# A change to a kernel

A Trainium2 kernel in raw Bass. Each change is traced through the code before it is run; then its result is given, and at the end why.

## The inputs

From the reference program:

~~~python
D_MODEL = 1024
BATCH = 1
SEQ = 1024
DEPTH = 1
ATTN_HEADS = 8
HEAD_DIM = 64
KV_GROUPS = 2
HEADS_PER_GROUP = ATTN_HEADS // KV_GROUPS
ATTN_DIM = ATTN_HEADS * HEAD_DIM
KV_DIM = KV_GROUPS * HEAD_DIM
N_NSA_BRANCHES = 3
CMP_BLOCK = 32
CMP_STRIDE = 16
CMP_HIDDEN = 2 * HEAD_DIM
SLC_BLOCK = 64
N_SELECT = 16
WINDOW = 512
Q_BLOCK = 64
FORCE_BONUS = 1000.0
RWKV_HEADS = 8
RWKV_HEAD_DIM = 64
RWKV_DIM = RWKV_HEADS * RWKV_HEAD_DIM
W_LORA = 64
A_LORA = 64
G_LORA = 128
RWKV_MIX_DIM = 3 * RWKV_DIM + W_LORA + A_LORA + G_LORA
N_BRANCHES = 2
D_FF = 4 * D_MODEL
NSA_DIM = ATTN_DIM + 6 * KV_DIM + N_NSA_BRANCHES * ATTN_HEADS
PROJ_DIM = NSA_DIM + RWKV_MIX_DIM + N_BRANCHES * D_MODEL
RMS_EPS = 1e-6
GN_EPS = 64e-5
NEG_INF = -1e30
kernel_name = "nsa_rwkv7_gated_hybrid"
_drawn_inputs = setup_inputs
def setup_inputs(seed: int = 0) -> dict:
    key = jax.random.key(seed)
    ks = jax.random.split(key, 32)
    f32 = jnp.float32
    nrm = lambda k, shape, s: jax.random.normal(k, shape, f32) * s
    L = DEPTH
    ramp = jnp.arange(RWKV_DIM, dtype=f32) / (RWKV_DIM - 1)
    return {
        "x": nrm(ks[0], (BATCH, SEQ, D_MODEL), 1.0),
        "mix_norm": 1.0 + nrm(ks[1], (L, D_MODEL), 0.02),
        "w_in": nrm(ks[2], (L, D_MODEL, PROJ_DIM), D_MODEL ** -0.5),
        "q_gain": 1.0 + nrm(ks[3], (L, HEAD_DIM), 0.02),
        "k_gain": 1.0 + nrm(ks[4], (L, N_NSA_BRANCHES, HEAD_DIM), 0.02),
        "cmp_pos": nrm(ks[5], (L, 2, CMP_BLOCK, HEAD_DIM), 0.1),
        "cmp_w1": nrm(ks[6], (L, 2, CMP_BLOCK * HEAD_DIM, CMP_HIDDEN), (CMP_BLOCK * HEAD_DIM) ** -0.5),
        "cmp_w2": nrm(ks[7], (L, 2, CMP_HIDDEN, HEAD_DIM), CMP_HIDDEN ** -0.5),
        "w_attn_branch": nrm(ks[8], (L, ATTN_DIM, D_MODEL), ATTN_DIM ** -0.5),
        "tok_mix": jax.random.uniform(ks[9], (L, RWKV_MIX_DIM), f32),
        "w0": -6.0 + 5.0 * ramp ** 0.9 + nrm(ks[10], (L, RWKV_DIM), 0.1),
        "w_lora_up": nrm(ks[11], (L, W_LORA, RWKV_DIM), 0.5 * W_LORA ** -0.5),
        "a0": nrm(ks[12], (L, RWKV_DIM), 0.1),
        "a_lora_up": nrm(ks[13], (L, A_LORA, RWKV_DIM), A_LORA ** -0.5),
        "g_lora_up": nrm(ks[14], (L, G_LORA, RWKV_DIM), G_LORA ** -0.5),
        "k_k": 0.85 + nrm(ks[15], (L, RWKV_DIM), 0.02),
        "k_a": 1.0 + nrm(ks[16], (L, RWKV_DIM), 0.02),
        "r_k": nrm(ks[17], (L, RWKV_HEADS, RWKV_HEAD_DIM), 0.1),
        "ln_x_w": 1.0 + nrm(ks[18], (L, RWKV_DIM), 0.02),
        "ln_x_b": nrm(ks[19], (L, RWKV_DIM), 0.02),
        "w_rwkv_branch": nrm(ks[20], (L, RWKV_DIM, D_MODEL), RWKV_DIM ** -0.5),
        "w_out": nrm(ks[21], (L, D_MODEL, D_MODEL), D_MODEL ** -0.5),
        "ffn_norm": 1.0 + nrm(ks[22], (L, D_MODEL), 0.02),
        "w_ffn_up": nrm(ks[23], (L, D_MODEL, D_FF), D_MODEL ** -0.5),
        "w_ffn_down": nrm(ks[24], (L, D_FF, D_MODEL), D_FF ** -0.5),
    }
def setup_inputs(seed=0):
    import zlib
    import numpy as np
    out = dict(_drawn_inputs(seed))
    spreads = {}
    factors = {'mix_norm': 4.429,
     'q_gain': 59.876,
     'k_gain': 64.0,
     'cmp_pos': 31.704,
     'w_lora_up': 17.775,
     'a0': 4.823,
     'k_k': 64.0,
     'k_a': 8.0,
     'ln_x_w': 64.0,
     'ln_x_b': 64.0,
     'ffn_norm': 25.672,
     'cmp_w1': 3.254,
     'cmp_w2': 2.743}
    for name, (base, spread) in spreads.items():
        noise = np.random.default_rng([zlib.crc32(name.encode()), seed]).standard_normal(out[name].shape)
        drawn = base * np.exp(spread * noise) if base else spread * noise
        out[name] = __import__('jax').numpy.asarray(drawn.astype(out[name].dtype))
    for name, factor in factors.items():
        out[name] = (out[name] * factor).astype(out[name].dtype)
    return out
~~~

## The kernel

This version passes the check below. Parts that the changes do not touch are left out, as marked.

~~~python
import numpy as np
import concourse.bass as bass
from concourse import mybir
from contextlib import ExitStack, contextmanager
F32 = mybir.dt.float32
BF16 = mybir.dt.bfloat16
F32R = mybir.dt.float32r
ALU = mybir.AluOpType
ACT = mybir.ActivationFunctionType
AX = mybir.AxisListType
P = 128
T = 1024
# ... lines 13 to 15 left out
NH = 8
HD = 64
PAIRS = NH // 2
NQT = T // P
WIN_TILES = 512 // P
NCMP = (T - 32) // 16 + 1
# ... lines 22 to 28 left out
TOKC = 280
# ... lines 30 to 77 left out
def cleared_semaphores(nc, prefix):
    made = {}
    def sem(name):
        if name not in made:
            made[name] = nc.alloc_semaphore(prefix + name)
        return made[name]
    yield sem
    nc.clear_and_free_semaphores(list(made.values()))
# ... lines 86 to 89 left out
    def at(self, off, *shape):
        n = int(np.prod(shape))
        ap = self.t[:, off:off + n]
        if len(shape) == 1:
            return ap
        names = "abcd"[:len(shape)]
        kw = {x: s for x, s in zip(names, shape)}
        return ap.rearrange("p (" + " ".join(names) + ") -> p " + " ".join(names), **kw)
# ... lines 98 to 102 left out
O_VT = 8 * 1024
WORK = 22528
def par(A, i, n=1):
    return A.at(O_PAR + i, n)
def cst(A, name):
    o, w = _c[name]
    return A.at(O_CST + o, w)
# ... lines 110 to 122 left out
def split_weights(pool, raw, W, loaded, rounded, split, product, begun, n_pairs):
    def pair(i):
        for s in range(2):
            pool.wait_ge(loaded[s], 16 * i + 16)
            if not isinstance(i, int):
                pool.wait_ge(product[s], 2 * i)
                pool.sem_inc(begun, 1)
            pool.tensor_copy(W[:, s, 0], raw[:, s]).then_inc(rounded[s], 1)
            pool.wait_ge(rounded[s], i + 1)
            if not isinstance(i, int):
                pool.sem_inc(begun, 1)
# ... lines 134 to 141 left out
        last = pe.matmul(out, W[:, s, 1, c, :], hi_of(x)[:, c, cols], start=False, stop=c == chunks - 1)
    return last
def slot_semaphores(sem):
    return [[sem(f"{n}{s}") for s in range(2)] for n in ("loaded", "rounded", "split", "product")] + [sem("poolbegun")]
HALVES = [slice(h * HALF, (h + 1) * HALF) for h in range(2)]
def load_and_norm(nc, A, PS, x_in, cst_in, par_in, X, SQ, U):
    RSTD = A.at(O_RSTD, 1024)
    with (nc.semaphore("n_const") as const_in, nc.semaphore("n_x0") as x0, nc.semaphore("n_x1") as x1,
          nc.semaphore("n_sq") as squared, nc.semaphore("n_scaled") as scaled, nc.semaphore("n_hi") as hi,
          nc.semaphore("n_sum") as summed, nc.semaphore("n_rms") as rms, nc.semaphore("n_rs") as rs,
          nc.Block() as block):
        @block.sync
        def _(sp):
            sp.dma_start(A.at(O_CST, NCST), cst_in).then_inc(const_in, 16)
            sp.dma_start(A.at(O_PAR, NPAR), par_in).then_inc(const_in, 16)
            for c in range(KC):
                if c >= 2:
                    sp.wait_ge((x0, x1)[c % 2], 16 * (c // 2))
                sp.dma_start(X[:, c, :], x_in[c * P:(c + 1) * P, :]).then_inc((x0, x1)[c % 2], 16)
        @block.scalar
        def _(act):
            for c in range(KC):
                act.wait_ge((x0, x1)[c % 2], 16 * (c // 2 + 1))
                if c >= 2:
                    act.wait_ge(summed, c - 1)
                act.activation(SQ[:, c % 2, :], X[:, c, :], ACT.Square).then_inc(squared, 1)
            act.wait_ge(summed, KC)
            act.activation(RSTD, PS[:, 0:2, :], ACT.Sqrt, scale=1.0 / D, bias=cst(A, "eps")).then_inc(rms, 1)
            for c in range(KC):
                act.wait_ge(scaled, c + 1)
                act.activation(hi_of(U)[:, c, :], X[:, c, :], ACT.Copy).then_inc(hi, 1)
        @block.tensor
        def _(pe):
            pe.wait_ge(const_in, 32)
            for c in range(KC):
# ... lines 177 to 180 left out
                last.then_inc(summed, 1)
        @block.vector
        def _(dve):
# ... lines 184 to 186 left out
            for c in range(KC + 1):
                if c < KC:
                    dve.scalar_tensor_tensor(X[:, c, :], X[:, c, :], par(A, MIXN + c), RSTD, ALU.mult,
                                             ALU.mult).then_inc(scaled, 1)
                if c >= 1:
                    dve.wait_ge(hi, c)
                    dve.tensor_tensor(lo_of(U)[:, c - 1, :], X[:, c - 1, :], hi_of(U)[:, c - 1, :].bitcast(F32),
                                      ALU.subtract)
def project(nc, A, PS, w_in, n_tiles, OUT, U, raw, W, tag, gates=None):
    n_pairs = n_tiles // 2
    with ExitStack() as ctx:
        sem = ctx.enter_context(cleared_semaphores(nc, tag + "_"))
        loaded, rounded, split, product, begun = slot_semaphores(sem)
# ... lines 200 to 227 left out
        def _(pe):
            with pe.Fori(0, n_pairs) as i:
                for s in range(2):
                    pe.wait_ge(split[s], i + 1)
                    for h in range(2):
                        pe.wait_ge(free[s][h], i + 1)
                        three_passes(pe, PS[:, 2 * s + h, :], W, s, U, HALVES[h]).then_inc(product[s], 1)
        @block.scalar
        def _(act):
            if not gates:
                for s in range(2):
                    act.sem_inc(free[s][0], 1)
                with act.Fori(0, n_pairs) as i:
                    for s in range(2):
                        act.wait_ge(product[s], 2 * i + 1)
                        act.activation(OUT[:, 2 * i + s, HALVES[0]], PS[:, 2 * s, :], ACT.Copy).then_inc(free[s][0], 1)
                return
            for s in range(2):
                for h in range(2):
                    act.sem_inc(free[s][h], 1)
            def pair(i):
                for s in range(2):
                    for h in range(2):
                        act.wait_ge(product[s], 2 * i + h + 1)
# ... lines 252 to 255 left out
                        act.sem_inc(free[s][h], 1)
# ... lines 257 to 260 left out
        def _(dve):
            if gates:
                return
            for s in range(2):
                dve.sem_inc(free[s][1], 1)
            with dve.Fori(0, n_pairs) as i:
                for s in range(2):
                    dve.wait_ge(product[s], 2 * i + 2)
                    dve.tensor_copy(OUT[:, 2 * i + s, HALVES[1]], PS[:, 2 * s + 1, :]).then_inc(free[s][1], 1)
def project_tokens(nc, A, PS, w_in, VT, U, RAW, W):
    with (nc.semaphore("t_loaded") as loaded, nc.semaphore("t_product") as product,
          nc.semaphore("t_out") as out, nc.semaphore("t_tanh") as tanh, nc.semaphore("t_hi") as hi,
          nc.semaphore("t_lo") as lo, nc.Block() as block):
# ... lines 274 to 277 left out
        def _(pe):
            pe.wait_ge(lo, 1)
            for t in range(NQT):
# ... lines 281 to 286 left out
                last.then_inc(product, 1)
        @block.vector
        def _(dve):
            dve.wait_ge(hi, 1)
            dve.tensor_tensor(W[:, 1], RAW, W[:, 0].bitcast(F32), ALU.subtract).then_inc(lo, 1)
            for t in range(NQT):
                dve.wait_ge(product, t + 1)
                dve.tensor_copy(VT[:, t, :], PS[:, t, 0:TOKC]).then_inc(out, 1)
            dve.wait_ge(tanh, 1)
            dve.tensor_scalar(VT[:, :, 256:TOKC], VT[:, :, 256:TOKC], 0.5, 0.5, ALU.mult, ALU.add)
        @block.scalar
        def _(act):
            act.wait_ge(loaded, 16)
            act.activation(W[:, 0], RAW, ACT.Copy).then_inc(hi, 1)
            act.wait_ge(out, NQT)
            act.activation(VT[:, :, 256:TOKC], VT[:, :, 256:TOKC], ACT.Tanh, scale=0.5).then_inc(tanh, 1)
def norm_heads(nc, A, WK, PS, NSA, KPAD):
    SQ = WK.at(4096, 2, HALF)
    R = WK.at(5120, 2, HALF)
    GAINS = A.at(O_SMALL, 3)
    units = [(i, h) for i in range(6) for h in range(2)]
    with (nc.semaphore("h_sq") as squared, nc.semaphore("h_sum") as summed, nc.semaphore("h_root") as root,
          nc.semaphore("h_inv") as inverse, nc.semaphore("h_done") as done, nc.semaphore("h_zero") as zero,
# ... lines 310 to 316 left out
        def _(act):
            def root_of(n):
                act.wait_ge(summed, n + 1)
                if n >= 2:
                    act.wait_ge(done, n - 1)
                act.activation(R[:, n % 2, :], PS[:, n % 2, :], ACT.Sqrt, scale=1.0 / HD,
                               bias=cst(A, "eps")).then_inc(root, 1)
            for n, (i, h) in enumerate(units):
                if n >= 2:
                    act.wait_ge(summed, n - 1)
                act.activation(SQ[:, n % 2, :], NSA[:, i, h * HALF:(h + 1) * HALF], ACT.Square).then_inc(squared, 1)
# ... lines 328 to 331 left out
        def _(pe):
            for n in range(len(units)):
# ... lines 334 to 336 left out
                pe.matmul(PS[:, n % 2, :], cst(A, "blockones"), SQ[:, n % 2, :],
                          start=True, stop=True).then_inc(summed, 1)
        @block.vector
        def _(dve):
            dve.tensor_scalar(GAINS[:, 0:1], par(A, QG), 0.125, None, ALU.mult).then_inc(zero, 1)
            dve.wait_ge(zero, 1)
            for n, (i, h) in enumerate(units):
                cols = slice(h * HALF, (h + 1) * HALF)
                dve.wait_ge(root, n + 1)
                dve.reciprocal(R[:, n % 2, :], R[:, n % 2, :]).then_inc(inverse, 1)
                dve.wait_ge(inverse, n + 1)
                if i < PAIRS:
                    dve.scalar_tensor_tensor(NSA[:, i, cols], NSA[:, i, cols], GAINS[:, 0:1], R[:, n % 2, :],
                                             ALU.mult, ALU.mult).then_inc(done, 1)
                else:
                    b = i - PAIRS
                    for g in range(2):
                        rows = slice(64 * g, 64 * g + 64)
                        last = dve.scalar_tensor_tensor(KPAD[rows, 2 * b + g, cols], NSA[rows, i, cols],
# ... lines 356 to 358 left out
def compress(nc, A, WK, PS, NSA, KPC, VC, w1_in, w2_in, pos_in):
    W1 = WK.at(4096, 2, 32, CMP_HID)
    KV = WK.at(4096 + 8192, 2, 2, 1024)
    POS = WK.at(4096 + 12288, 2, 32)
    W2 = WK.at(4096 + 12288 + 64, 2, HD)
    H = WK.at(4096 + 12288 + 192, 4, CMP_HID)
    Q = WK.at(4096 + 12288 + 704, 4, CMP_HID)
    HT = WK.at(4096 + 12288 + 1216, 4, NCMP)
    SQ = WK.at(4096 + 12288 + 1216 + 252, NCMP)
    KR = WK.at(4096 + 12288 + 1216 + 252 + 63, NCMP)
    with ExitStack() as ctx:
        sem = lambda n: ctx.enter_context(nc.semaphore("c_" + n))
        loaded, posed, hidden, copied, squared, inner, tanh, gelu, turned, turned_out, out2, k_sq, k_sum, k_root, step = (
            sem(x) for x in ("loaded", "posed", "hidden", "copied", "squared", "inner", "tanh", "gelu", "turned",
# ... lines 373 to 383 left out
        def _(dve):
            dve.wait_ge(loaded2, 48)
            for v in range(2):
                src = NSA[:, 6 + v, :].rearrange("p (n s) -> p n s", s=16)
                for b in range(2):
                    dve.tensor_tensor(KV[:, v, b, :].rearrange("p (n s) -> p n s", s=16), src,
                                      POS[:, v, 16 * b:16 * b + 16].unsqueeze(1).to_broadcast([P, 64, 16]),
                                      ALU.add).then_inc(posed, 1)
            dve.wait_ge(hidden, 4)
            dve.tensor_copy(H[0:NCMP], PS[0:NCMP, 0:4, 0:CMP_HID]).then_inc(copied, 1)
            dve.wait_ge(squared, 1)
            dve.tensor_scalar(Q[0:NCMP], Q[0:NCMP], 0.044715, 1.0, ALU.mult, ALU.add).then_inc(step, 1)
            dve.wait_ge(step, 1)
            dve.tensor_tensor(Q[0:NCMP], Q[0:NCMP], H[0:NCMP], ALU.mult).then_inc(inner, 1)
            dve.wait_ge(tanh, 1)
            dve.scalar_tensor_tensor(H[0:NCMP], Q[0:NCMP], 1.0, H[0:NCMP], ALU.add, ALU.mult).then_inc(gelu, 1)
            dve.wait_ge(turned, 1)
            dve.tensor_scalar(HT, PS[:, 4, 0:4 * NCMP].rearrange("p (a n) -> p a n", a=4), 0.5, None,
                              ALU.mult).then_inc(turned_out, 1)
            dve.wait_ge(out2, 1)
            dve.tensor_copy(VC[0:NCMP], PS[0:NCMP, 6, 0:2 * HD].rearrange("p (g d) -> p g d", g=2))
# ... lines 405 to 408 left out
            for g in range(2):
                rows = slice(64 * g, 64 * g + 64)
                dve.scalar_tensor_tensor(KPC[rows, g, :], PS[rows, 5, 0:NCMP], par(A, KG)[rows], KR[rows, :],
                                         ALU.mult, ALU.mult)
        @block.tensor
        def _(pe):
            pe.wait_ge(loaded, 32)
            for v in range(2):
                pe.wait_ge(posed, 2 * v + 2)
                for g in range(2):
                    rows = slice(64 * g, 64 * g + 64)
                    for p in range(32):
                        kv = KV[rows, v, p // 16, :].rearrange("p (n s) -> p n s", s=16)
                        last = pe.matmul(PS[0:NCMP, 2 * v + g, 0:CMP_HID],
                                         kv[:, p // 16:p // 16 + NCMP, p % 16], W1[rows, v, p, :],
                                         start=p == 0, stop=p == 31)
                    last.then_inc(hidden, 1)
            pe.wait_ge(gelu, 1)
            for a in range(4):
                last = pe.transpose(PS[:, 4, a * NCMP:(a + 1) * NCMP], H[0:NCMP, a, :], cst(A, "ident")[0:NCMP, 0:NCMP])
            last.then_inc(turned, 1)
            pe.wait_ge(turned_out, 1)
            for g in range(2):
                pe.matmul(PS[64 * g:64 * g + 64, 5, 0:NCMP], W2[:, 0, :], HT[:, g, :], start=True, stop=True)
            for g in range(2):
                last = pe.matmul(PS[0:NCMP, 6, g * HD:(g + 1) * HD], HT[:, 2 + g, :], W2[:, 1, :], start=True, stop=True)
            last.then_inc(out2, 1)
            pe.wait_ge(k_sq, 1)
            pe.matmul(PS[:, 7, 0:NCMP], cst(A, "blockones"), SQ, start=True, stop=True).then_inc(k_sum, 1)
        @block.scalar
        def _(act):
            act.wait_ge(copied, 1)
            act.activation(Q[0:NCMP], H[0:NCMP], ACT.Square).then_inc(squared, 1)
            act.wait_ge(inner, 1)
            act.activation(Q[0:NCMP], Q[0:NCMP], ACT.Tanh, scale=float(np.sqrt(2.0 / np.pi))).then_inc(tanh, 1)
            act.wait_ge(out2, 1)
            act.activation(SQ, PS[:, 5, 0:NCMP], ACT.Square).then_inc(k_sq, 1)
# ... lines 446 to 455 stand in the diff
    NM = WK.at(at + 192, 2, 3)
# ... lines 457 to 467 stand in the diff
        lo, hi = window(qt)
        return ([("slc", k, k * P) for k in range(qt + 1)]
# ... lines 470 to 478 stand in the diff
    per_engine = [[evacuated_by(qt).count(e) for qt in range(NQT)] for e in range(2)]
    def unit(qt, j, g):
        return 8 * qt + 2 * j + g
    def chunk_count(qt, j, g, k):
        return 8 * sum(n_chunks[:qt]) + (2 * j + g) * n_chunks[qt] + k + 1
# ... lines 484 to 509 stand in the diff
        q_copied = sem("qcopied")
        scored_slc = sem("scoredslc")
        scored_win = sem("scoredwin")
        maxed = sem("maxed")
# ... lines 514 to 542 stand in the diff
                pe.wait_ge(q_copied, 4 * qt + j + 1)
                if not first:
                    pe.wait_ge(exp_slc, u)
                n = (qt + 1) * P
                for b in range(0, n, HALF):
                    w = min(HALF, n - b)
                    diag = b + w == n
                    pe.matmul(S_slc[:, b:b + w], QB, KPAD[:, g, b:b + w], start=True, stop=not diag)
                last = pe.matmul(S_slc[:, n - P:n], IDENTB, DIAGB, start=False, stop=True)
                last.then_inc(scored_slc, 1)
                if not first:
                    pe.wait_ge(exp_win, u)
                n = (hi - lo) * P
                for b in range(0, n, HALF):
                    w = min(HALF, n - b)
                    old = b == 0 and qt >= WIN_TILES
                    diag = b + w == n
                    pe.matmul(S_win[:, b:b + w], QB, KPAD[:, 2 + g, lo * P + b:lo * P + b + w], start=True,
                              stop=not (old or diag))
                    if old:
                        pe.matmul(S_win[:, 0:P], IDENTB, WINB, start=False, stop=not diag)
                    if diag:
                        pe.matmul(S_win[:, n - P:n], IDENTB, DIAGB, start=False, stop=True)
                pe.matmul(S_win[:, CMP_AT:CMP_AT + NCMP], QB, KPC[:, g, :], start=True, stop=False)
# ... lines 567 to 587 stand in the diff
                                                PB[:, g, col:col + NCMP], cst(A, "ident"))
                        else:
# ... lines 590 to 630 stand in the diff
                dve.tensor_reduce(NM[:, g, SLC:SLC + 1], S_slc[:, 0:(qt + 1) * P], axis=AX.X, op=ALU.max,
                                  negate=True).then_inc(maxed, 1)
                dve.wait_ge(scored_win, u + 1)
                dve.tensor_reduce(NM[:, g, WIN:WIN + 1], S_win[:, 0:(hi - lo) * P], axis=AX.X, op=ALU.max,
# ... lines 635 to 666 stand in the diff
                act.wait_ge(maxed, 3 * u + 3)
                act.activation(PB[:, g, 1024:1024 + (hi - lo) * P], S_win[:, 0:(hi - lo) * P], ACT.Exp,
                               bias=NM[:, g, WIN:WIN + 1], accum_out=L[:, g, WIN:WIN + 1])
                act.activation(PB[:, g, 1664:1664 + NCMP], S_win[:, CMP_AT:CMP_AT + NCMP], ACT.Exp,
# ... lines 671 to 687 stand in the diff
    R = NV.at(7 * 1024, 2, HALF)
    LORA = NV.at(O_VT, HALF)
    HALFB = A.at(O_SMALL, 8)
    order = [12, 13] + list(range(4, 8)) + list(range(0, 4)) + list(range(8, 12))
    with ExitStack() as ctx:
        sem = ctx.enter_context(cleared_semaphores(nc, "m_"))
        loaded, diff, mixed, tanh_in, product, tanh_out, affine = (
            sem(x) for x in ("loaded", "diff", "mixed", "tanhin", "product", "tanhout", "affine"))
        squared, summed, clamped, root, inverse, keyed, half_bias = (
            sem(x) for x in ("squared", "summed", "clamped", "root", "inverse", "keyed", "halfbias"))
        block = ctx.enter_context(nc.Block())
        units = [(j, h) for j in range(PAIRS) for h in range(2)]
        @block.sync
        def _(sp):
            sp.dma_start(LORA, lora_in).then_inc(loaded, 16)
        @block.vector
        def _(dve):
            dve.tensor_scalar(HALFB, par(A, W0, 8), 0.5, None, ALU.mult).then_inc(half_bias, 1)
            def mix(n):
                i, b = order[n], n % 2
                if n >= 2:
                    dve.wait_ge(mixed, n - 1)
                dve.tensor_tensor(DIFF[:, b, 1:T], RJ[:, i, 0:T - 1], RJ[:, i, 1:T], ALU.subtract)
                dve.tensor_scalar(DIFF[:, b, 0:1], RJ[:, i, 0:1], -1.0, None, ALU.mult).then_inc(diff, 1)
                dve.wait_ge(diff, n + 1)
                dve.scalar_tensor_tensor(RJ[:, i, :], DIFF[:, b, :], par(A, MU + i), RJ[:, i, :],
                                         ALU.mult, ALU.add).then_inc(mixed, 1)
            for n in range(6):
                mix(n)
            for n, (j, h) in enumerate(units):
                cols = slice(h * HALF, (h + 1) * HALF)
                dve.wait_ge(mixed, 3 + j)
                dve.wait_ge(summed, n + 1)
                dve.tensor_scalar(R[:, n % 2, :], PS[:, n % 2, :], 1e-24, None, ALU.max).then_inc(clamped, 1)
                dve.wait_ge(root, n + 1)
                dve.reciprocal(R[:, n % 2, :], R[:, n % 2, :]).then_inc(inverse, 1)
                dve.wait_ge(inverse, n + 1)
# ... lines 725 to 729 left out
            dve.tensor_scalar(RJ[:, 13, :], RJ[:, 13, :], 0.5, 0.5, ALU.mult, ALU.add)
            for n, (j, h) in enumerate(units):
                cols = slice(h * HALF, (h + 1) * HALF)
                dve.wait_ge(tanh_out, 2 * n + 2)
                dve.tensor_scalar(DEC[:, j, cols], DEC[:, j, cols], -0.5 * DECAY_SCALE, -0.5 * DECAY_SCALE,
                                  ALU.mult, ALU.add)
                dve.tensor_scalar(AA[:, j, cols], AA[:, j, cols], 0.5, 0.5, ALU.mult, ALU.add)
        @block.scalar
        def _(act):
            for n, (j, h) in enumerate(units):
                act.wait_ge(mixed, 3 + j)
                if n >= 2:
                    act.wait_ge(summed, n - 1)
# ... lines 743 to 750 left out
            for n, (j, h) in enumerate(units):
                cols = slice(h * HALF, (h + 1) * HALF)
                for x, dst in enumerate((DEC, AA)):
                    act.wait_ge(product, 2 * n + x + 1)
# ... lines 755 to 757 left out
        def _(pe):
            for n in range(len(units)):
# ... lines 760 to 762 left out
                pe.matmul(PS[:, n % 2, :], cst(A, "blockones"), SQ[:, n % 2, :], start=True, stop=True).then_inc(summed, 1)
            pe.wait_ge(loaded, 16)
            pe.wait_ge(tanh_in, 1)
            for n, (j, h) in enumerate(units):
                for x in range(2):
# ... lines 768 to 770 left out
                    pe.matmul(PS[:, 2 + 2 * x + n % 2, :], LORA[rows, j * P:(j + 1) * P],
                              RJ[rows, 12, h * HALF:(h + 1) * HALF], start=True, stop=True).then_inc(product, 1)
def rwkv_chunks(nc, A, NV, WK, PS, RJ, DEC, AA, KN):
# ... lines 774 to 776 left out
    room += [WK.at(x, 8, C) for x in range(14 * 1024, WORK - 511, 512)]
# ... lines 778 to 783 left out
    AMV = WK.at(12 * 1024, 8, 2, C)
    GH = WK.at(13 * 1024, 8, 2, C)
# ... lines 786 to 811 left out
    rows = lambda x: slice(64 * x, 64 * x + 64)
    W_LAST = E1[:, :, C - 1:C].to_broadcast([P, 8, C])
    with ExitStack() as ctx:
        sem = ctx.enter_context(cleared_semaphores(nc, "r_"))
# ... lines 816 to 823 left out
        def _(act):
            act.sem_inc(sem("y0"), 1)
            act.sem_inc(sem("qq"), 1)
            with act.Fori(0, 8) as it:
                def wait(n):
                    act.wait_ge(sem(n), it + 1)
                def copy(dst, src, done):
                    act.activation(dst, src, ACT.Copy).then_inc(sem(done), 1)
# ... lines 832 to 837 left out
                copy(flat(Vt), PS[:, 6, :], "v_out")
                wait("t_b")
                copy(flat(Bt), PS[:, 7, :], "b_out")
                wait("t_k")
                copy(flat(Kt), PS[:, 2, :], "k_out")
                wait("t_a")
                copy(AMV[:, :, 0, :], bank(3), "a_out")
                for src, dst, b in (("l2", L2, 6), ("l4", L4, 6), ("l8", L8, 6), ("t4", TT, 7), ("t5", TT, 7)):
                    wait("p_" + src)
                    copy(dst, bank(b), src)
# ... lines 848 to 856 left out
        def _(dve):
            dve.sem_inc(sem("r2"), 1)
            dve.sem_inc(sem("pp"), 1)
            with dve.Fori(0, 8) as it:
# ... lines 861 to 864 left out
                def add(dst, a, b, done):
                    dve.tensor_tensor(dst, a, b, ALU.add).then_inc(sem(done), 1)
                def eight(x):
                    return x[:, it, :].rearrange("p (a b) -> p a b", b=C)
                dve.tensor_tensor_scan(flat(LW), cst(A, "scan"), D8[:, it, :], 0.0, ALU.mult,
                                       ALU.add).then_inc(sem("lw"), 1)
                wait("lw")
                dve.tensor_tensor(flat(E0), flat(LW), D8[:, it, :], ALU.subtract).then_inc(sem("lwx"), 1)
                dve.tensor_scalar(flat(KM), A8[:, it, :], -1.0, A.at(O_PAR + KA, 8)[:, bass.ds(it, 1)],
                                  ALU.add, ALU.mult).then_inc(sem("kmt"), 1)
# ... lines 875 to 931 left out
        def _(pe):
            with pe.Fori(0, 8) as it:
                def wait(n):
                    pe.wait_ge(sem(n), it + 1)
                def before(n):
                    pe.wait_ge(sem(n), it + 1)
                def started():
                    pe.sem_inc(sem("begun"), 1)
# ... lines 940 to 945 left out
                def turn(out_bank, src, done):
                    for m in range(4):
                        last = pe.transpose(dual(out_bank, m), src[:, 2 * m:2 * m + 2, :], cst(A, "ident"))
                    last.then_inc(sem(done), 1)
# ... lines 950 to 986 left out
                pe.matmul(PS[:, 4, :], cst(A, "blockones"), flat(E2), start=True, stop=True).then_inc(sem("bonus_sum"), 1)
# ... lines 988 to 1063 left out
def rwkv_scan(nc, A, NV, PS, RJ, DEC, AA):
    S = NV.at(4 * 1024, 2, PAIRS, C)
    chunk = lambda x, n: x[:, 0:PAIRS, n * C:(n + 1) * C]
    with (nc.semaphore("s_moved") as moved, nc.semaphore("s_state") as state, nc.semaphore("s_read") as read,
          nc.semaphore("s_y") as y_done, nc.Block() as block):
# ... lines 1069 to 1089 left out
        def _(dve):
            dve.memset(S[:, 0], 0.0).then_inc(state, 1)
            def out(n):
                dve.wait_ge(read, n + 1)
                y0 = chunk(RJ.first[:, 4:8, :], n)
                dve.tensor_tensor(y0, y0, PS[:, 2 + n % 2, 0:PAIRS * C].rearrange("p (a b) -> p a b", b=C),
                                  ALU.add).then_inc(y_done, 1)
            for n in range(NCH):
                if n < NCH - 1:
# ... lines 1099 to 1101 left out
                    dve.tensor_tensor(S[:, (n + 1) % 2], PS[:, n % 2, 0:PAIRS * C].rearrange("p (a b) -> p a b", b=C),
                                      chunk(AA, n), ALU.add).then_inc(state, 1)
                out(n)
def rwkv_out(nc, A, NV, PS, RJ, g_in):
    GUP = NV.at(O_VT, HALF)
    W = NV.at(4 * 1024, 8, HALF)
    with ExitStack() as ctx:
        sem = ctx.enter_context(cleared_semaphores(nc, "g_"))
        loaded, mean, centred, squared, var, root, inverse, gate, out, step = (
            sem(x) for x in ("loaded", "mean", "centred", "squared", "var", "root", "inverse", "gate", "out", "step"))
# ... lines 1112 to 1117 left out
        def _(pe):
            pe.wait_ge(loaded, 16)
            for n in range(len(units) + 1):
                if n < len(units):
# ... lines 1122 to 1124 left out
                    pe.matmul(PS[:, n % 2, :], cst(A, "blockones"), RJ[:, 4 + j, cols], start=True, stop=True).then_inc(mean, 1)
                if n >= 1:
# ... lines 1127 to 1132 left out
                    pe.matmul(PS[:, 2 + k % 2, :], cst(A, "blockones"), W[:, k % 2, :], start=True, stop=True).then_inc(var, 1)
# ... lines 1134 to 1136 left out
        def _(act):
            for n, (j, cols) in enumerate(units):
# ... lines 1139 to 1145 left out
                act.activation(W[:, 2 + n % 2, :], PS[:, 2 + n % 2, :], ACT.Sqrt, scale=1.0 / HD,
                               bias=cst(A, "gneps")).then_inc(root, 1)
        @block.vector
        def _(dve):
            def centre(n):
                j, cols = units[n]
                dve.wait_ge(mean, n + 1)
                dve.scalar_tensor_tensor(RJ[:, 4 + j, cols], PS[:, n % 2, :], -1.0 / HD, RJ[:, 4 + j, cols],
                                         ALU.mult, ALU.add).then_inc(centred, 1)
            centre(0)
            for n, (j, cols) in enumerate(units):
# ... lines 1157 to 1161 left out
                dve.reciprocal(R, R).then_inc(inverse, 1)
                dve.wait_ge(inverse, n + 1)
                dve.scalar_tensor_tensor(Y, Y, par(A, LNW + j), R, ALU.mult, ALU.mult).then_inc(step, 1)
                dve.wait_ge(step, 2 * n + 1)
                dve.scalar_tensor_tensor(Y, Y, par(A, LNB + j), RJ[:, 8 + j, cols], ALU.add, ALU.add).then_inc(step, 1)
# ... lines 1167 to 1169 left out
def split_tiles(nc, tag, sources, R):
    with nc.semaphore(tag + "_hi") as hi, nc.Block() as block:
        @block.scalar
        def _(act):
            for c, x in enumerate(sources):
                act.activation(hi_of(R)[:, c, :], x, ACT.Copy).then_inc(hi, 1)
        @block.vector
        def _(dve):
            for c, x in enumerate(sources):
                dve.wait_ge(hi, c + 1)
                dve.tensor_tensor(lo_of(R)[:, c, :], x, hi_of(R)[:, c, :].bitcast(F32), ALU.subtract)
def merge(nc, A, PS, w_in, gates, Y, M, GT, raw, W):
    n_pairs = KC // 2
    with ExitStack() as ctx:
        sem = ctx.enter_context(cleared_semaphores(nc, "e_"))
        loaded, rounded, split, product, begun = slot_semaphores(sem)
# ... lines 1186 to 1207 left out
        def _(pe):
            with pe.Fori(0, n_pairs) as i:
                for s in range(2):
                    pe.wait_ge(split[s], i + 1)
                    pe.wait_ge(merged[s], 2 * i + 1)
                    for h in range(2):
# ... lines 1214 to 1220 left out
                        last.then_inc(product[s], 1)
        @block.vector
        def _(dve):
            for s in range(2):
                dve.sem_inc(merged[s], 1)
            with dve.Fori(0, n_pairs) as i:
                for s in range(2):
                    dve.wait_ge(gate[s], 16 * i + 16)
                    for h in range(2):
                        dve.wait_ge(product[s], 2 * i + h + 1)
                        for x in range(2):
                            dve.scalar_tensor_tensor(GT[:, s, x, HALVES[h]], GT[:, s, x, HALVES[h]], 1.0,
                                                     PS[:, 4 * s + 2 * h + x, :], ALU.add, ALU.mult).then_inc(part[s], 1)
                        dve.wait_ge(part[s], 4 * i + 2 * h + 2)
                        dve.tensor_tensor(M[:, 2 * i + s, HALVES[h]], GT[:, s, 0, HALVES[h]], GT[:, s, 1, HALVES[h]],
                                          ALU.add).then_inc(merged[s], 1)
def project_out(nc, A, PS, x_in, w_in, M, X, raw, W):
    n_pairs = KC // 2
    with ExitStack() as ctx:
        sem = ctx.enter_context(cleared_semaphores(nc, "o_"))
        loaded, rounded, split, product, begun = slot_semaphores(sem)
# ... lines 1242 to 1251 left out
        def _(pe):
            with pe.Fori(0, n_pairs) as i:
                for s in range(2):
                    pe.wait_ge(split[s], i + 1)
                    for h in range(2):
                        pe.wait_ge(added[s], 2 * i + 1)
                        three_passes(pe, PS[:, 2 * s + h, :], W, s, M, HALVES[h]).then_inc(product[s], 1)
# ... lines 1259 to 1262 left out
        def _(dve):
            dve.wait_ge(x_loaded, 16)
            for s in range(2):
                dve.sem_inc(added[s], 1)
            with dve.Fori(0, n_pairs) as i:
                for s in range(2):
                    for h in range(2):
                        dve.wait_ge(product[s], 2 * i + h + 1)
                        dve.scalar_tensor_tensor(X[:, 2 * i + s, HALVES[h]], PS[:, 2 * s + h, :], 0.5,
                                                 X[:, 2 * i + s, HALVES[h]], ALU.mult, ALU.add).then_inc(added[s], 1)
def norm_again(nc, A, PS, X, H, SQ, TMP):
    R = A.at(O_RSTD, 1024)
    with (nc.semaphore("f_sq") as squared, nc.semaphore("f_sum") as summed, nc.semaphore("f_rms") as rms,
          nc.semaphore("f_rs") as rs, nc.semaphore("f_scaled") as scaled, nc.semaphore("f_hi") as hi,
          nc.semaphore("f_lo") as lo, nc.Block() as block):
# ... lines 1278 to 1311 left out
def mlp(nc, A, PS, w_in, H, F, X, R, out, raw, W):
    GROUPS = DFF // 1024
    with ExitStack() as ctx:
        sem = ctx.enter_context(cleared_semaphores(nc, "p_"))
        loaded, rounded, split, product, begun_pool = slot_semaphores(sem)
        relu = [sem("relu0"), sem("relu1")]
        square = [sem("square0"), sem("square1")]
        hi = [sem("hi0"), sem("hi1")]
        inner = [sem("inner0"), sem("inner1")]
        added = [sem("added0"), sem("added1")]
        stored = sem("stored")
        begun = sem("inner_begun")
# ... lines 1324 to 1395 left out
def layer(nc, x, cst_in, par_in, w_nsa, w_tok, w1, w2, pos, w_rw, lora, g_up, w_gate, w_merge, w_out, w_mlp, out,
# ... lines 1397 to 1406 left out
    with ExitStack() as whole:
        A = Arena(sb(whole, "base", BASE))
        first = sb(whole, "tiles_rk", 8 * 1024)[:, :].rearrange("p (c n) -> p c n", c=8)
        PS = whole.enter_context(nc.psum_tensor("psum", [P, 8, HALF], F32))
        with ExitStack() as mixing:
            second = sb(mixing, "tiles_v", 6 * 1024)[:, :].rearrange("p (c n) -> p c n", c=6)
            NV = Arena(sb(mixing, "attn_tiles", 8 * 1024 + 8 * TOKC))
            RJ = Tiles(first, second)
            NSA = NV.at(0, 8, 1024)
            VT = NV.at(O_VT, 8, TOKC)
# ... lines 1417 to 1428 left out
            with ExitStack() as phase:
                WK = Arena(sb(phase, "work", WORK))
                KPAD = WK.at(0, 4, 1024)
                KPC = WK.at(22232, 2, NCMP)
                VC = WK.at(22232 + 2 * NCMP, 2, HD)
# ... lines 1434 to 1504 left out
~~~

## The check

Each version is built for the chip and then run in the instruction-level simulator with its race detector on. The run must end, and the outputs must be finite and agree with the reference within bounds. A version can fail by a data race, a semaphore race, a deadlock, NaN or inf, wrong values, a read of memory that it has not written, or a refusal by the build. The simulator fills memory that was never written with NaN and refuses most reads of bytes that still belong to an earlier tile.

## Change 1, to the kernel above

~~~diff
--- before.py
+++ after.py
@@ -446,10 +446,10 @@
             act.wait_ge(k_sum, 1)
             act.activation(KR, PS[:, 7, 0:NCMP], ACT.Sqrt, scale=1.0 / HD, bias=cst(A, "eps")).then_inc(k_root, 1)
 def attention(nc, A, WK, PS, NSA, KPAD, KPC, VT, VC):
-    PT = WK.at(4096, 2, 14, PAIRS, P)
-    PB = WK.at(18432, 2, 1728)
-    QB = WK.at(21888, P)
-    at = 22016
+    PT = WK.at(4096, 2, 14, P)
+    PB = WK.at(8192, 2, 1728)
+    QB = WK.at(12288, P)
+    at = 12416
     IDENTB = WK.at(at, 64).bitcast(BF16)
     DIAGB = WK.at(at + 64, 64).bitcast(BF16)
     WINB = WK.at(at + 128, 64).bitcast(BF16)
@@ -457,11 +457,15 @@
     L = WK.at(at + 198, 2, 3)
     RL = WK.at(at + 204, 2, 3)
     SC = WK.at(at + 210, 2, 3)
+    OT = WK.at(at + 216, 2, HD)
     CMP, SLC, WIN = 0, 1, 2
     S_slc = PS[:, 0:2, :].rearrange("p a n -> p (a n)")
     S_win = PS[:, 2:4, :].rearrange("p a n -> p (a n)")
     CMP_AT = 640
-    T_BANK, O_BANK = 4, 7
+    T_BANK = 4
+    O = PS[:, 7, 0:6 * HD].rearrange("p (g b d) -> p g b d", g=2, b=3)
+    FLIP = PS[:, 7, 6 * HD:6 * HD + P]
+    KINDS = {"cmp": CMP, "slc": SLC, "win": WIN}
     def window(qt):
         return max(0, qt - WIN_TILES), qt + 1
     def blocks(qt):
@@ -470,9 +474,7 @@
                 + [("win", k, 1024 + (k - lo) * P) for k in range(lo, hi)] + [("cmp", 0, 1664)])
     def chunks(qt):
         b = list(enumerate(blocks(qt)))
-        n = qt + 1
-        out = [b[k:min(k + 4, n)] for k in range(0, n, 4)]
-        return out + [b[k:k + 4] for k in range(n, len(b), 4)]
+        return [b[k:k + 4] for k in range(0, len(b), 4)]
     def evacuated_by(qt):
         return [k % 2 for k in range(len(chunks(qt)))]
     n_chunks = [len(chunks(qt)) for qt in range(NQT)]
@@ -484,26 +486,36 @@
     def out_count(e, qt, j, g, k):
         return (8 * sum(per_engine[e][:qt]) + (2 * j + g) * per_engine[e][qt]
                 + evacuated_by(qt)[:k + 1].count(e))
-    def in_order(eng, front, back, after):
-        front(0, 0, 0)
+    nothing = lambda *unit: None
+    def in_order(eng, scores, values, turn, flip):
+        scores(0, 0, 0)
         for qt in range(NQT):
+            scores(qt, 0, 1)
+            if qt > 0:
+                values(qt - 1, PAIRS - 1, 1)
+            turn(qt, 0, 0)
+            if qt > 0:
+                flip(qt - 1, PAIRS - 1)
             def pair(j):
-                front(qt, j, 1)
-                back(qt, j, 0)
-                front(qt, j + 1, 0)
-                back(qt, j, 1)
+                scores(qt, j + 1, 0)
+                values(qt, j, 0)
+                turn(qt, j, 1)
+                scores(qt, j + 1, 1)
+                values(qt, j, 1)
+                turn(qt, j + 1, 0)
+                flip(qt, j)
             if qt == 0:
                 for j in range(PAIRS - 1):
                     pair(j)
             else:
                 with eng.Fori(0, PAIRS - 1) as j:
                     pair(j)
-            front(qt, PAIRS - 1, 1)
-            back(qt, PAIRS - 1, 0)
             if qt + 1 < NQT:
-                front(qt + 1, 0, 0)
-            back(qt, PAIRS - 1, 1)
-            after(qt)
+                scores(qt + 1, 0, 0)
+            values(qt, PAIRS - 1, 0)
+            turn(qt, PAIRS - 1, 1)
+        values(NQT - 1, PAIRS - 1, 1)
+        flip(NQT - 1, PAIRS - 1)
     with ExitStack() as ctx:
         sem = ctx.enter_context(cleared_semaphores(nc, "a_"))
         masks = sem("masks")
@@ -514,29 +526,31 @@
         exp_slc = sem("expslc")
         exp_win = sem("expwin")
         inverse = sem("inverse")
+        unseen = sem("unseen")
         factor = sem("factor")
-        scaled = sem("scaled")
         turned = sem("turned")
         out_by = [sem("outact"), sem("outdve")]
-        summed = sem("summed")
-        begun = [sem("begun")]
+        product = sem("product")
+        combined = sem("combined")
+        flipped = sem("flipped")
         stored = sem("stored")
+        begun = sem("begun")
         block = ctx.enter_context(nc.Block())
         @block.gpsimd
         def _(pool):
             for dst, name in ((IDENTB, "ident"), (DIAGB, "diagneg"), (WINB, "winneg")):
                 last = pool.tensor_copy(dst, cst(A, name))
             last.then_inc(masks, 1)
-            def front(qt, j, g):
+            def scores(qt, j, g):
                 if g == 0:
                     if not (isinstance(j, int) and unit(qt, j, g) == 0):
                         pool.wait_ge(scored_win, unit(qt, j, g))
                     pool.tensor_copy(QB, NSA[:, j, qt * P:(qt + 1) * P]).then_inc(q_copied, 1)
-            in_order(pool, front, lambda qt, j, g: None, lambda qt: None)
+            in_order(pool, scores, nothing, nothing, nothing)
         @block.tensor
         def _(pe):
             pe.wait_ge(masks, 1)
-            def front(qt, j, g):
+            def scores(qt, j, g):
                 u = unit(qt, j, g)
                 first = isinstance(u, int) and u == 0
                 lo, hi = window(qt)
@@ -567,21 +581,34 @@
                 last = pe.matmul(S_win[:, CMP_AT:CMP_AT + NCMP], cst(A, "ident"),
                                  cst(A, "cmask")[:, qt * NCMP:(qt + 1) * NCMP], start=False, stop=True)
                 last.then_inc(scored_win, 1)
-            def back(qt, j, g):
+            def values(qt, j, g):
                 u = unit(qt, j, g)
+                for e in range(2):
+                    if per_engine[e][qt]:
+                        pe.wait_ge(out_by[e], out_count(e, qt, j, g, n_chunks[qt] - 1))
+                if not (isinstance(u, int) and u < 2):
+                    pe.wait_ge(combined, 3 * u - 3)
+                pe.sem_inc(begun, 1)
+                todo = blocks(qt)
+                for x, (kind, k, _) in enumerate(todo):
+                    rows = NCMP if kind == "cmp" else P
+                    v = (VC[0:NCMP, g, :] if kind == "cmp" else
+                         VT[:, k, (kind == "win") * P + g * HD:(kind == "win") * P + (g + 1) * HD])
+                    same = [y for y, t in enumerate(todo) if t[0] == kind]
+                    last = pe.matmul(O[:, g, KINDS[kind], :], PT[0:rows, g, x, :], v,
+                                     start=x == same[0], stop=x == same[-1])
+                last.then_inc(product, 1)
+            def turn(qt, j, g):
+                u = unit(qt, j, g)
+                pe.wait_ge(exp_slc, u + 1)
                 for k, chunk in enumerate(chunks(qt)):
                     kinds = {kind for _, (kind, _, _) in chunk}
-                    pe.wait_ge(scaled, 3 * u + (3 if "cmp" in kinds else 2 if "win" in kinds else 1))
+                    if kinds & {"win", "cmp"}:
+                        pe.wait_ge(exp_win, u + 1)
                     if k >= 3:
                         e = evacuated_by(qt)[k - 3]
                         pe.wait_ge(out_by[e], out_count(e, qt, j, g, k - 3))
-                    else:
-                        before = max(x for x in range(n_chunks[qt]) if x % 3 == k % 3)
-                        e = evacuated_by(qt)[before]
-                        v = out_count(e, qt, j, g, before) - per_engine[e][qt]
-                        if not (isinstance(v, int) and u == 0):
-                            pe.wait_ge(out_by[e], v)
-                    pe.sem_inc(begun[0], 1)
+                    pe.sem_inc(begun, 1)
                     for x, (_, (kind, _, col)) in enumerate(chunk):
                         if kind == "cmp":
                             last = pe.transpose(PS[0:NCMP, T_BANK + k % 3, x * P:(x + 1) * P],
@@ -590,41 +617,31 @@
                             last = pe.transpose(PS[:, T_BANK + k % 3, x * P:(x + 1) * P],
                                                 PB[:, g, col:col + P], cst(A, "ident"))
                     last.then_inc(turned, 1)
-            def after(qt):
-                for e in range(2):
-                    pe.wait_ge(out_by[e], out_count(e, qt, PAIRS - 1, 1, n_chunks[qt] - 1))
-                if qt >= 1:
-                    pe.wait_ge(stored, qt)
-                for g in range(2):
-                    todo = blocks(qt)
-                    for x, (kind, k, _) in enumerate(todo):
-                        rows = NCMP if kind == "cmp" else P
-                        v = (VC[0:NCMP, g, :] if kind == "cmp" else
-                             VT[:, k, (kind == "win") * P + g * HD:(kind == "win") * P + (g + 1) * HD])
-                        last = pe.matmul(PS[g * HD:(g + 1) * HD, O_BANK, :], v,
-                                         PT[0:rows, g, x, :, :].rearrange("p a n -> p (a n)"),
-                                         start=x == 0, stop=x == len(todo) - 1)
-                last.then_inc(summed, 1)
-            in_order(pe, front, back, after)
+            def flip(qt, j):
+                n = 4 * qt + j
+                pe.wait_ge(combined, 6 * n + 6)
+                if not (isinstance(n, int) and n == 0):
+                    pe.wait_ge(stored, n)
+                pe.sem_inc(begun, 1)
+                pe.transpose(FLIP, OT, cst(A, "ident")).then_inc(flipped, 1)
+            in_order(pe, scores, values, turn, flip)
         def copy_out(eng, e, copy, qt, j, g):
             for k, chunk in enumerate(chunks(qt)):
                 if evacuated_by(qt)[k] != e:
                     continue
                 eng.wait_ge(turned, chunk_count(qt, j, g, k))
-                if qt >= 1:
-                    eng.wait_ge(summed, qt)
                 x0 = chunk[0][0]
                 whole = [c for c in chunk if c[1][0] != "cmp"]
                 if whole:
-                    last = copy(PT[:, g, x0:x0 + len(whole), j, :],
+                    last = copy(PT[:, g, x0:x0 + len(whole), :],
                                 PS[:, T_BANK + k % 3, 0:len(whole) * P].rearrange("p (a n) -> p a n", n=P))
                 if len(whole) < len(chunk):
                     x = len(whole)
-                    last = copy(PT[0:NCMP, g, x0 + x, j, :], PS[0:NCMP, T_BANK + k % 3, x * P:(x + 1) * P])
+                    last = copy(PT[0:NCMP, g, x0 + x, :], PS[0:NCMP, T_BANK + k % 3, x * P:(x + 1) * P])
                 last.then_inc(out_by[e], 1)
         @block.vector
         def _(dve):
-            def front(qt, j, g):
+            def scores(qt, j, g):
                 u = unit(qt, j, g)
                 lo, hi = window(qt)
                 dve.wait_ge(scored_slc, u + 1)
@@ -635,32 +652,38 @@
                                   negate=True).then_inc(maxed, 1)
                 dve.tensor_reduce(NM[:, g, CMP:CMP + 1], S_win[:, CMP_AT:CMP_AT + NCMP], axis=AX.X, op=ALU.max,
                                   negate=True).then_inc(maxed, 1)
-            def back(qt, j, g):
+            def values(qt, j, g):
                 u = unit(qt, j, g)
-                lo, hi = window(qt)
+                dve.wait_ge(product, u + 1)
+                if not (isinstance(u, int) and u < 2):
+                    dve.wait_ge(flipped, 4 * qt + j)
+                dve.tensor_scalar(OT[:, g, :], O[:, g, 0, :], SC[:, g, 0:1], None, ALU.mult).then_inc(combined, 1)
+                for b in (1, 2):
+                    dve.wait_ge(combined, 3 * u + b)
+                    dve.scalar_tensor_tensor(OT[:, g, :], O[:, g, b, :], SC[:, g, b:b + 1], OT[:, g, :], ALU.mult,
+                                             ALU.add).then_inc(combined, 1)
+            def turn(qt, j, g):
+                u = unit(qt, j, g)
+                copy_out(dve, 1, lambda o, i: dve.tensor_copy(o, i), qt, j, g)
                 dve.wait_ge(exp_win, u + 1)
                 dve.reciprocal(RL[:, g, :], L[:, g, :]).then_inc(inverse, 1)
-                dve.wait_ge(inverse, u + 1 + min(qt, 1) * 0)
+                dve.wait_ge(inverse, u + 1)
                 if qt == 0:
                     dve.tensor_tensor(RL[:, g, CMP:CMP + 1], RL[:, g, CMP:CMP + 1], cst(A, "flag"),
-                                      ALU.mult).then_inc(masks, 1)
-                    dve.wait_ge(masks, u + 2)
+                                      ALU.mult).then_inc(unseen, 1)
+                    dve.wait_ge(unseen, u + 1)
                 gate = VT[:, qt, 256:TOKC].rearrange("p (g j c) -> p g j c", g=2, c=3)[:, g, j, :]
                 dve.tensor_tensor(SC[:, g, :], RL[:, g, :], gate, ALU.mult).then_inc(factor, 1)
                 dve.wait_ge(factor, u + 1)
-                for at_, n, c in ((0, (qt + 1) * P, SLC), (1024, (hi - lo) * P, WIN), (1664, NCMP, CMP)):
-                    dve.tensor_scalar(PB[:, g, at_:at_ + n], PB[:, g, at_:at_ + n], SC[:, g, c:c + 1], None,
-                                      ALU.mult).then_inc(scaled, 1)
-                copy_out(dve, 1, lambda o, i: dve.tensor_copy(o, i), qt, j, g)
-            in_order(dve, front, back, lambda qt: None)
+            in_order(dve, scores, values, turn, nothing)
         @block.scalar
         def _(act):
-            def front(qt, j, g):
+            def scores(qt, j, g):
                 u = unit(qt, j, g)
                 lo, hi = window(qt)
                 if not (isinstance(u, int) and u < 2):
-                    if isinstance(u, int) or qt > 0:
-                        act.wait_ge(turned, free_count(qt, j, g))
+                    act.wait_ge(turned, free_count(qt, j, g))
+                    act.wait_ge(inverse, u - 1)
                 act.wait_ge(maxed, 3 * u + 1)
                 act.activation(PB[:, g, 0:(qt + 1) * P], S_slc[:, 0:(qt + 1) * P], ACT.Exp,
                                bias=NM[:, g, SLC:SLC + 1], accum_out=L[:, g, SLC:SLC + 1]).then_inc(exp_slc, 1)
@@ -671,17 +694,16 @@
                                bias=NM[:, g, CMP:CMP + 1], accum_out=L[:, g, CMP:CMP + 1]).then_inc(exp_win, 1)
             def free_count(qt, j, g):
                 if isinstance(j, int):
-                    u = unit(qt, j, g) - 2
-                    q0, r = divmod(u, 8)
+                    q0, r = divmod(unit(qt, j, g) - 2, 8)
                     return chunk_count(q0, r // 2, r % 2, n_chunks[q0] - 1)
                 return chunk_count(qt, j - 1, g, n_chunks[qt] - 1)
-            def back(qt, j, g):
+            def turn(qt, j, g):
                 copy_out(act, 0, lambda o, i: act.activation(o, i, ACT.Copy), qt, j, g)
-            def after(qt):
-                act.wait_ge(summed, qt + 1)
-                act.activation(NSA[:, 0:PAIRS, qt * P:(qt + 1) * P],
-                               PS[:, O_BANK, :].rearrange("p (a n) -> p a n", n=P), ACT.Copy).then_inc(stored, 1)
-            in_order(act, front, back, after)
+            def flip(qt, j):
+                n = 4 * qt + j
+                act.wait_ge(flipped, n + 1)
+                act.activation(NSA[:, j, qt * P:(qt + 1) * P], FLIP, ACT.Copy).then_inc(stored, 1)
+            in_order(act, scores, nothing, turn, flip)
 def mix_and_lora(nc, A, NV, PS, RJ, DEC, AA, KN, lora_in):
     DIFF = NV.at(4 * 1024, 2, 1024)
     SQ = NV.at(6 * 1024, 2, HALF)
~~~

### Trace

1. Hunks in order.
- Buffers: `PT` loses its PAIRS axis, `PB`, `QB` and `at` move down, and `OT` is new at `at + 216`.
- Bank 7 is split into `O` (384 columns) and `FLIP` (128 columns).
- `chunks` now lets slc blocks share a chunk with win and cmp.
- `in_order` takes scores/values/turn/flip.
- Semaphores: `unseen`, `product`, `combined` and `flipped` are new; `scaled` and `summed` go.
- Pool: rename only.
- PE: `values` multiplies per unit, `turn` transposes with fewer waits, `flip` transposes `OT` into `FLIP`.
- `copy_out`: the `summed` wait goes.
- DVE: `values` combines three branches and `turn` computes the factors. ACT: `inverse` wait added, `flip` stores to `NSA`.

2. Space.
- `PT` is 2*14*128 = 3584, 4096 to 7680. `PB` is 8192 to 11648, `QB` 12288 to 12416.
- The masks end at 12608, `SC` ends at 12416+216 = 12632, and `OT` ends at 12760.
- `KPC` starts at 22232 and `KPAD` ends at 4096, so nothing overlaps.
- Blocks at qt=7: 8 slc + 5 win + 1 cmp = 14, which fits.

3. Order, with u = 8qt+2j+g. It runs scores 0, scores 1, turn 0, scores 2, values 0, turn 1, scores 3, values 1, turn 2, flip 0, scores 4. The boundary gives scores 8, values 6, turn 7, scores 9, values 7, turn 8, flip 3. The end is values 63, flip 31. Each unit occurs once per engine, and all engines share the order.

4. Deadlock on the first trips?
- PE scores 1 needs `exp_slc` 1: ACT needs `maxed` 1, and DVE scores 0 needs only PE scores 0.
- PE scores 2 needs exp of unit 1, and DVE scores 1 comes before DVE turn 0.
- ACT scores 2 waits `inverse` >= 1; DVE turn 0 gives it after `exp_win` 1.
- PE values 0 waits `out_by[0]` 1, from ACT turn 0, which precedes ACT scores 2.
- PE scores 3 needs exp 2, hence DVE scores 2, which precedes DVE values 0.
- PE flip 0 waits `combined` 6. DVE values 1 needs `product` 2, already issued by PE.
- DVE values 2 waits `flipped` 1, behind PE flip 0.
- Middle trip qt=3, j=1: DVE values 26 and 27 wait `flipped` 13; pairs 0 to 12 are flipped before PE scores 28 and PE values 26.
- Last: flip 31 waits `combined` 192 = 3*64 and `stored` 31. No cycle.

5. Transpose banks 4 to 6. The old wait for k<3 is gone. Can turn u overwrite chunks of u-1? PE runs values u-1 before turn u, and it waits `out_by[e]` at `n_chunks[qt] - 1`. At most 4 chunks exist (14/4), and k=3 waits for chunk 0. At qt=0 there is one chunk, on engine 0, and `if per_engine[e][qt]` skips engine 1. Closed.

6. Mixed chunks. At qt=0 the single chunk holds slc, win, cmp: `exp_slc` is waited first, then `exp_win` through `kinds & {"win", "cmp"}`. `whole` excludes cmp, which comes last, so its index x is right. It is copied on 63 partitions, and `values` reads `PT[0:rows...]` with rows = 63. No unwritten bytes are read.

7. `PT` reuse: the copy of u writes slot g, last read by PE values u-2. The copy waits `turned` of u, issued after values u-1 on PE. The Trainium skill's tensor engine page has matmuls start and complete in program order, so this holds.

8. `PB`, `L`, `NM`. ACT scores u waits `turned` through unit u-2 and `inverse` >= u-1, which includes unit u-2. With symbolic j, `chunk_count(qt, j - 1, ...)` for scores j+1 is pair j, equal to u-2. `NM[g]` is rewritten after `scored_slc` u+1; PE scores u-1 had waited `exp_win` u-1, covering unit u-2. Closed.

9. DVE dependencies. `RL`: `inverse` u+1. At qt=0, `unseen` is u+1 and only DVE increments it. `SC`: `factor` u+1. For `OT`, three increments per unit with waits 3u+1 and 3u+2 order each read-modify-write. `O[:, g]` of u is overwritten by u+2, whose PE wait is 3(u+2)-3 = 3u+3. `OT` is rewritten only after `flipped` 4qt+j. `RL`'s three columns keep cmp, slc, win, and `KINDS` gives the same indices.

10. Arithmetic and legality.
- `PT` [128 keys, 128 queries] as stationary against v [128, 64] gives [128 queries, 64]; the fp32 output slice stays in one bank.
- Scaling by `SC` is per query, now the partition, so it equals scaling the probabilities.
- `OT` [queries, g, d] transposes to rows 64g+d, the row layout of the old product.
- DVE's `scalar_tensor_tensor` has one PSUM tensor, `O`, and one SBUF tensor, `OT`.
- Groups in bank 7 run one kind after another, each with its own start and stop. A later start clears bits but not data, as the Trainium skill's PSUM page states, so finished slices survive.

11. `NSA[:, j, qt]` is overwritten by ACT flip. Its query reader is the pool copy for (qt, j), complete before both units were scored. K and V rows are other tiles. `FLIP` is overwritten after `stored` n. Closed.

12. Bank 7 is shared. Is every access from two engines ordered by bank?
- Odd units where DVE copies: PE values u waits `out_by[1]` of unit u, issued behind DVE values u-1.
- At qt=0 `per_engine[1][0]` is 0, so PE values 1 (columns 192-383) has no wait on DVE values 0 (columns 0-191). The `combined` wait is skipped for u < 2.
- ACT's read of `FLIP` for pair n against PE values 2n+2: `out_by[0]` of unit 2n+2 comes from ACT turn 2n+2, before ACT flip n. The exp that PE scores 2n+4 waits for is also earlier. This is unordered too.

13. So bytes are disjoint, yet the bank is not protected by a semaphore. The Trainium skill's PSUM page calls accesses of the same bank and quadrant at the same time a collision; it needs overlap in time. In the FLIP case PE issues scores 2n+4 first (except after flip 30, where none are left), at least two fp32 score groups plus masks, while ACT needs one 128-column copy. At qt=0 PE has turn 1 and scores 3, which waits for the exp of unit 2, while DVE has three 64-column operations. Actual overlap looks unlikely, though no line excludes it.

14. Weighing. Buffers, counts, order, shapes and byte-level hazards all close. The riskiest new access is PE values 2n+2 into bank 7 beside ACT's read of `FLIP`. Its bytes are separate (`6 * HD` onwards against 0-383), and, except for n = 30, scores lie in between. A detector that demands order by bank alone would report it as a race. The forecast is a pass, with that race as the main alternative.

Verdict before the run: it passes the check (chance of passing: 66 in 100).

### Result

The version failed with a data race.

~~~text
PsumBankConflict: PSUM bank conflict (core 0): PE WRITE(psum) and the earlier DVE READ(psum) both use PSUM bank 7, partitions 0-31, and nothing orders them: the earlier instruction is DVE instruction #107 and engine PE is only synchronized with DVE instructions through #104.
Prior Instruction I-3907 : DVE TensorScalarPtr wait:S[a_combined]>=2 out=[dt.float32@work_set+12632:[[22528, 128], [1, 64]]] in=[dt.float32@psum_set+3712:[[4096, 128], [1, 64]], dt.float32@work_set+12628:[[22528, 128], [1, 1]], dt.float32@work_set+12632:[[22528, 128], [1, 64]]] op0=AluOpType.mult reverse0=False op1=AluOpType.add reverse1=False apply_transpose=False is_tensor_scalar_addr=False is_scalar_tensor_tensor=True is_tensor_tensor_scan=False negate_second_output=False  update:S[a_combined]++1
Current Instruction I-2173 :  PE Matmult out=[dt.float32@psum_set+3840:[[4096, 128], [1, 64]]] in=[dt.float32@attn_tiles_set+8256:[[10432, 128], [1, 64]], dt.float32@work_set+5888:[[22528, 128], [1, 128]]] start_tensor_calc=True stop_tensor_calc=True tile_size=(128, 128) tile_position=(0, 0) 
~~~

## Trying a fix

Step 12 names two gaps. In the message PE #I-2173 writes column 256, `O[:, 1, SLC]`, of bank 7 while DVE #107 reads column 128, `O[:, 0, WIN]`. PE `values` must wait for `combined` through u-1 and, before even units, for `stored` through the last pair.

~~~diff
--- before.py
+++ after.py
@@ -587,6 +587,8 @@
                     if per_engine[e][qt]:
                         pe.wait_ge(out_by[e], out_count(e, qt, j, g, n_chunks[qt] - 1))
-                if not (isinstance(u, int) and u < 2):
-                    pe.wait_ge(combined, 3 * u - 3)
+                if not (isinstance(u, int) and u < 1):
+                    pe.wait_ge(combined, 3 * u)
+                    if g == 0:
+                        pe.wait_ge(stored, 4 * qt + j)
                 pe.sem_inc(begun, 1)
                 todo = blocks(qt)
~~~

`combined` at 3u puts every `O` read of unit u-1 before PE `values` u. `stored` at 4qt+j puts the `FLIP` reads of earlier pairs before it, and so before the DVE reads that wait for `product`. The risk is deadlock: DVE `values` u-1 needs PE scores u+1, `product` u and earlier flips, and ACT flip n needs PE flip n; PE issues all of these before the waiting unit. A fault later in the run remains possible. Chance of passing: 88 in 100.

The patched version passed the check.

The run confirms that bank 7 is ordered well enough for the check; the patched version was not run on a chip. The patch cures the fault. Only at qt=0 is the `combined` wait new order, since later tiles wait for `out_by[1]` behind DVE's combine. The added `stored` wait was not tested alone. It leaves the `stored` wait in `flip` redundant.

## Why change 1 failed

The rule, from the message and the PSUM page alike, goes by bank and quadrant, so disjoint columns do not help. Before the change, within `attention`, PE wrote bank 7 only in `after`, from the second tile on behind `stored`, and ACT read it behind `summed`.

A chip is exposed too: per that page an overlap in time raises `PSUM_COLLISION` and the read mostly returns wrong data. Whether these two would overlap was not run.

The trace in hindsight. Step 12 found the exact pair: "PE values 1 (columns 192-383) has no wait on DVE values 0". Step 13 let it go with "Actual overlap looks unlikely", and step 14 forecast a pass. Step 13 weighed overlap in time, but the check has a race detector, and step 14 itself says that a detector demanding order by bank alone would report the `FLIP` case as a race. The PSUM page says to guard by bank × quadrant with a semaphore. Both were available before the run.

Step 12's second case, ACT's read of `FLIP` against PE values 2n+2, is likewise unordered in the failing version; the patched version orders it by `stored`. Step 12 missed a third pair: DVE `values` for unit 2n+2 waits for `flipped`, not `stored`, so it can read `O` beside ACT's read of `FLIP`. In the patched version DVE's `product` wait inherits PE's `stored` wait. Neither was reported by the run.

To carry over. When a change puts several regions used by different engines in one PSUM bank, require that semaphores order every cross-engine pair on a bank and quadrant, directly or through other waits, reads included and columns ignored, and try the tile where a conditional wait drops out. A timing estimate does not close such a pair.
